# A change to a kernel

A Trainium2 kernel in raw Bass. Each change is traced through the code before it is run; then its result is given, and at the end why.

## The inputs

From the reference program:

~~~python
D_MODEL = 1024
BATCH = 1
SEQ = 1024
DEPTH = 1
DEC_BATCH = 8
DEC_SEQ = 1
PAST_LEN = 8192
PAGE_SIZE = 128
N_META = 16
RET_HEADS = 4
RET_HEAD_DIM = 128
RET_W = RET_HEADS * RET_HEAD_DIM
CONV_CH = D_MODEL - RET_W
CONV_WIDTH = 31
CHUNK = 128
ROPE_BASE = 10000.0
D_FF = ((8 * D_MODEL // 3 + 255) // 256) * 256
IN_COLS = 4 * RET_W + 2 * CONV_CH
EPS = 1e-6
kernel_name = "hymba_retnet_conformer_decode_step"
_drawn_inputs = setup_inputs
def setup_inputs(seed: int = 0) -> dict:
    key = jax.random.key(seed)
    ks = jax.random.split(key, 20)
    f32 = jnp.float32
    nrm = lambda k, shape, s: jax.random.normal(k, shape, f32) * s
    gain = lambda k: 1.0 + nrm(k, (DEPTH, D_MODEL), 0.05)
    return {
        "x_prompt": nrm(ks[0], (BATCH, SEQ, D_MODEL), 1.0),
        "x_sample": nrm(ks[1], (DEC_BATCH, DEC_SEQ, D_MODEL), 1.0),
        "state_ret": nrm(ks[2], (DEPTH, DEC_BATCH, RET_HEADS, RET_HEAD_DIM, RET_HEAD_DIM), 0.1),
        "state_conv": nrm(ks[3], (DEPTH, DEC_BATCH, CONV_WIDTH - 1, CONV_CH), 0.5),
        "meta_tokens": nrm(ks[4], (N_META, D_MODEL), 1.0),
        "norm_mix_pre": gain(ks[5]),
        "norm_mix_post": gain(ks[6]),
        "norm_ffn_pre": gain(ks[7]),
        "norm_ffn_post": gain(ks[8]),
        "w_in": nrm(ks[9], (DEPTH, D_MODEL, IN_COLS), D_MODEL ** -0.5),
        "conv_w": nrm(ks[10], (DEPTH, CONV_WIDTH, CONV_CH), CONV_WIDTH ** -0.5),
        "conv_b": nrm(ks[11], (DEPTH, CONV_CH), 0.02),
        "conv_ln_g": 1.0 + nrm(ks[12], (DEPTH, CONV_CH), 0.05),
        "conv_ln_b": nrm(ks[13], (DEPTH, CONV_CH), 0.02),
        "w_out": nrm(ks[14], (DEPTH, RET_W + CONV_CH, D_MODEL), (RET_W + CONV_CH) ** -0.5),
        "w_ffn_in": nrm(ks[15], (DEPTH, D_MODEL, 2 * D_FF), D_MODEL ** -0.5),
        "w_ffn_out": nrm(ks[16], (DEPTH, D_FF, D_MODEL), D_FF ** -0.5),
    }
def setup_inputs(seed=0):
    import zlib
    import numpy as np
    out = dict(_drawn_inputs(seed))
    spreads = {}
    factors = {'conv_ln_b': 4.899}
    for name, (base, spread) in spreads.items():
        noise = np.random.default_rng([zlib.crc32(name.encode()), seed]).standard_normal(out[name].shape)
        drawn = base * np.exp(spread * noise) if base else spread * noise
        out[name] = __import__('jax').numpy.asarray(drawn.astype(out[name].dtype))
    for name, factor in factors.items():
        out[name] = (out[name] * factor).astype(out[name].dtype)
    return out
~~~

## The kernel

This version passes the check below. Parts that the changes do not touch are left out, as marked.

~~~python
from contextlib import ExitStack
import concourse.bass as bass
from concourse import mybir
ALU = mybir.AluOpType
ACT = mybir.ActivationFunctionType
AX_X = mybir.AxisListType.X
F32 = mybir.dt.float32
F32R = mybir.dt.float32r
P = 128
D = 1024
SEQ = 1024
META = 16
NS = 8
# ... lines 14 to 18 left out
CW = 31
# ... lines 20 to 25 left out
T_OUT = SEQ + NS
TILES = SEQ // P
# ... lines 28 to 36 left out
SLOTS = 4
FRAW = 3
HALF = T_OUT // 2
# ... lines 40 to 54 left out
N_IN = 24
N_OUT = 8
TAPS = (CT - 1) * CW
OUT_TILES = [(i * P, P) for i in range(TILES)] + [(SEQ, NS)]
MIX_PRODUCTS = {8: (-7, -6, -5), 9: (-4, -3), 10: (-2, -1)}
OPERAND = (0, 4, 2, 3, 5, 1, 6)
LAST_ORDER = (5, 7, 3, 4, 6, 1, 8, 0, 2)
# ... lines 62 to 73 left out
def build(nc, x_prompt, x_sample, state_ret, state_conv, meta, n_mix_pre, n_mix_post, n_ffn_pre,
          n_ffn_post, w_in, conv_w, conv_b, ln_g, ln_b, w_out, w_ffn_in, w_ffn_out,
          tab, tab_mask, tab_rope,
          y_prompt, y_sample, ret_prompt, conv_prompt, ret_sample, conv_sample):
    ctx = ExitStack()
    with ctx:
        def at(name, shape, off, dt=F32):
            return nc.alloc_sbuf_tensor_at(name, shape, dt, offset=off)
        def sem(name):
            return ctx.enter_context(nc.semaphore(name))
        A = (nc.sbuf_base + 31) // 32 * 32
        half_in, half_out = KT * T_IN * 4, KT * T_OUT * 4
        B = A + 2 * half_in
        C = B + 2 * half_in
        CTAIL = C + SLOTS * 4096 + SLOTS * 8192
# ... lines 89 to 97 left out
        x1_f = [at("x1_f0", [P, 28, P], x1_at[1][0]),
                at("x1_f1", [P, 28, P], B + 4 * tile_b + 2 * T_OUT * 4 - 12 * P * 4)]
# ... lines 100 to 110 left out
        o_last = at("o_last", [P, 9, D], A)
# ... lines 112 to 123 left out
        w_keep = [at(f"w_keep{i}", [P, 2, D // 2], B + 4 * tile_b + SLOTS * T_OUT * 4 + i * 4096, F32R)
                  for i in range(KEEP)]
        ffn_acc = at("ffn_acc", [P, KT, T_OUT], B + 4 * tile_b)
# ... lines 127 to 129 left out
        act_lo = at("act_lo", [P, 4, HALF], B + 2 * T_OUT * 4, F32R)
        x0_at = B + 4 * tile_b + KT * T_OUT * 4
# ... lines 132 to 157 left out
        h_fin = [at(f"h_fin{t}", [P, D], CTAIL + 4096 * t if t < 5 else x0_at + 4096 * (t - 5)) for t in range(9)]
# ... lines 159 to 193 left out
        s_tab, s_tab2, s_x, s_misc, s_gpre = sem("tables_in"), sem("rotation_and_mask_in"), [sem(f"x_in{t}") for t in range(9)], sem("misc_in"), sem("gain_pre_then_gain_last_in")
        s_nh = sem("neg_half_set_then_u_pad_zeroed_then_gain_diagonal_built")
        s_ss, s_var, s_rstd, s_xs, s_xT, s_xhi, s_xlo = (sem(n) for n in (
            "x_then_ffn_sumsq", "x_then_ffn_var", "x_then_ffn_rstd", "x_scaled", "x_transposed_then_ffn_gained", "xn_hi_done", "xn_lo_done"))
        s_cwT, s_cw, s_scT, s_sp = (sem(n) for n in (
            "convw_transposed", "convw_copied", "sconv_transposed", "sample_conv_products"))
        raw_in = [sem(f"raw_in{r}") for r in range(SLOTS)]
        s_whi, s_wlo = sem("w_hi_done"), sem("w_lo_done")
        s_job = sem("in_job_done")
        s_ab, s_t1, s_vg = sem("ab_evacuated"), sem("qk_times_cos"), sem("vg_evacuated")
        s_glu, s_sw, s_rot = sem("glu_done"), sem("qk_swapped"), sem("qk_rotated")
        s_sws = sem("swapped_times_sin")
        s_kTt = sem("k_transposed")
        s_tap, s_ptap, s_pprod = sem("conv_tap_done"), sem("tile0_tap_summed"), sem("tile0_tap_product")
        s_ysd = sem("sample_conv_done")
        s_smT, s_smc, s_vs, s_vm, s_km = (sem(n) for n in (
            "small_rows_transposed", "conv_rows_copied", "v_sample_done", "v_meta_done", "k_meta_done"))
        s_vTt, s_S, s_vtok, s_ktok, s_st, s_O, s_kv, s_R, s_sq, s_red, s_ovar, s_orstd, s_on, s_oT, s_ret, s_rhi, s_rlo = (
            sem(n) for n in ("v_transposed", "scores_done", "v_tok_done", "k_tok_done", "scores_masked", "o_done",
                             "kv_done", "R_done", "o_squared", "o_sumsq", "o_var", "o_rstd", "o_normed",
                             "oT_done", "ret_out", "ret_hi", "ret_lo"))
        s_kcol, s_sgam, s_vbd = (sem(n) for n in (
            "k_sample_scaled", "state_decayed", "state_updated"))
        s_vout, s_vb = sem("v_sample_out"), [sem(f"v_sample_rows{r}") for r in range(2)]
        s_rp, s_cpout, s_csout = sem("ret_prompt_out"), sem("conv_prompt_out"), sem("conv_sample_out")
        s_yT, s_bn, s_lvar, s_lrstd, s_nm, s_yn, s_ynT, s_cs, s_chi, s_clo = (sem(n) for n in (
            "y_transposed", "bn_stats_and_aggr", "ln_var", "ln_rstd", "ln_shift", "y_normed",
            "yn_transposed", "conv_out", "conv_hi", "conv_lo"))
        s_state = [sem(f"state_in_then_out{i}") for i in range(H)]
        s_os, s_qsp, s_ossq, s_osvar, s_osr, s_osn, s_osb, s_osg, s_oshi, s_oslo = (
            sem(n) for n in ("os_done", "sample_q_spread", "os_sumsq", "os_var", "os_rstd", "os_normed", "os_back", "os_gated",
                             "os_hi", "os_lo"))
        s_wojob, s_wo = sem("out_job_done"), sem("out_evacuated")
        s_gains = sem("gains_in")
        s_h_in = [sem(f"h_in{r}") for r in range(3)]
        s_mT, s_mss, s_mvar, s_mr, s_mg, s_h, s_hss, s_hvar, s_hr, s_hs, s_hT, s_fhi, s_flo = (sem(n) for n in (
            "mix_transposed", "mix_sumsq", "mix_var", "mix_rstd", "mix_scaled", "h_done", "h_sumsq", "h_var",
            "h_rstd", "h_scaled", "h_transposed", "xf_hi_done", "xf_lo_done"))
        s_xa, s_xs32, s_xs14, s_shi, s_slo = (sem(n) for n in (
            "x_first_half_copied", "x_sums_3_2", "x_sums_1_4", "x_sums_hi", "x_sums_lo"))
        s_spill = [sem(f"h_spilled{r}") for r in range(3)]
        s_ysmp = sem("ffn_samples_copied")
        s_tail = sem("h_back_in")
        fraw_in = [sem(f"ffn_raw_in{r}") for r in range(FRAW)]
        s_T, s_ohi, s_olo, s_asum, s_plo = (sem(n) for n in (
            "ffn_w_sums", "ffn_w_hi", "ffn_w_lo", "ffn_act_sums", "ffn_w_lo_pool"))
        s_pd, s_s1, s_s2, s_s3, s_c21, s_sgb, s_c22, s_p2, s_sga, s_c12, s_p1 = (sem(n) for n in (
# ... lines 241 to 252 stand in the diff
            return TILE_ORDER.index(t)
        def pairs_before(t):
            return 0 if t < 2 else 1 if t == TILES else t // 2 + 1
        def mix_pair(t):
            return MIX_PAIR[t]
        def mix_group(i):
            return mix[0][:, :, :, 2 * P:2 * P + NS] if i == SAMPLES else mix[i][:, :, :, 0:2 * P]
        def mix_sources(i):
            return slice(META + MIX_TILES[i][0] * P, META + MIX_TILES[i][1] * P)
        def mixT(r):
            return qT[:, r // 2, META + r % 2 * (2 * P):META + (r % 2 + 1) * (2 * P)]
        def tok_jobs(t):
            return N_OUT + t - 1
        def subs_of(first, k):
            return (0, 1) if not first or k >= 7 else (0,) if k < 0 else (1,)
        def products(g, k, s, first):
            return k + 8 if first and k < 7 else 28 * g + 2 * k + s + 1
        def splits(g, k):
            return k + 8 if k < 0 else 18 * g + 1 + k
        def hi_splits(g, k):
            return k + 8 if k < 0 else 21 * g + 1 + k
        def w_ops_at(k, first, last):
            if first:
                return (k + AHEAD,) if k >= 7 else ()
            return (k + AHEAD,) if k + AHEAD < (14 if last else 20) else ()
        def lo_ready(eng, g, k, first=False):
            if k == 20:
                eng.wait_ge(s_plo, 3 * g + 1)
            elif k in (0, 1) and not first:
                eng.wait_ge(s_plo, 3 * g - 1 + k)
            else:
                eng.wait_ge(s_olo, splits(g, k))
        def part_of(k):
            if k < 0:
                return 0, k + 7
            e, p = divmod(k, 7)
            return e, DOWN_P[p] if e == 2 else p
        def raw_pair(e):
            return ((0, 1), (2, 0), (1, 2))[e]
        def tile_order(j):
            return (0, 2, 3, 1) if j == 6 else (0, 1, 2, 3)
# ... lines 294 to 296 left out
        def side(first):
            return ffn_acc[:, 0, HALF:T_OUT] if first else x_side
        def gate_1(first):
            return ffn_acc[:, 1, HALF:T_OUT] if first else e_sg[:, :]
        def sub_cols(s):
            return slice(s * SUBW[0], s * SUBW[0] + SUBW[s])
# ... lines 303 to 330 left out
        def x_block(t):
            if t < 4:
                c = slice(t // 2 * P, t // 2 * P + P)
                return x0_hi[:, :, c], x0_lo[:, :, c], x0_sum[:, :, c]
            if t < TILES:
# ... lines 336 to 338 left out
        def x_rows(t, src, first=True):
            if t < TILES:
# ... lines 341 to 365 left out
        def conv_cols(k):
            return slice(META + (k - 1) * P, META + k * P)
# ... lines 368 to 378 left out
        def _(sp):
# ... lines 380 to 389 left out
            def load_unit(r, cols, done):
                sp.wait_ge(s_wlo, done)
                sp.dma_start(raw[:, r, :].rearrange("p (k n) -> p k n", k=KT), cols).then_inc(raw_in[r], 16)
# ... lines 393 to 433 left out
                sp.wait_ge(s_job, 3 * N_IN - SLOTS + r + 1)
                sp.dma_start(wo_raw[:, r, :].rearrange("p (k n) -> p k n", k=KT),
                             w_out_v[:, :, r * P:(r + 1) * P]).then_inc(raw_in[r], 16)
            sp.wait_ge(s_vbd, NS)
            for i in range(H):
                sp.dma_start(ret_sample[0, :, i].rearrange("b d e -> d b e"), state_sb[:, i]).then_inc(s_state[i], 16)
            sp.wait_ge(s_state[3], 32)
            sp.wait_ge(s_os, SLOTS)
            load_unit(3, w_out_v[:, :, 3 * P:4 * P], N_IN + SLOTS)
            for r in range(3):
                sp.wait_ge(s_state[r], 32)
                sp.wait_ge(s_whi, N_IN + r + 1)
                load_unit(r, w_out_v[:, :, (SLOTS + r) * P:(SLOTS + r + 1) * P], N_IN)
            sp.wait_ge(s_R, TILES + 1)
            sp.dma_start(ret_prompt[0, 0].rearrange("h d e -> d h e"), R[:, TILES % 2]).then_inc(s_rp, 16)
            load_unit(3, w_out_v[:, :, 7 * P:8 * P], N_IN + 2 * SLOTS)
            sp.wait_ge(s_clo, len(CONV_ORDER))
            sp.wait_ge(s_rlo, len(MIX_TILES))
            sp.wait_ge(s_oslo, 1)
            sp.wait_ge(s_rp, 16)
            sp.dma_start(gain_mp[:, :], n_mix_post[0:1, :].to_broadcast([P, D])).then_inc(s_gains, 16)
            sp.dma_start(gain_fp[:, :], n_ffn_pre[0:1, :].to_broadcast([P, D])).then_inc(s_gains, 16)
            def load_h(o):
                t = TILE_ORDER[o]
                c0, n = OUT_TILES[t]
                src = x_prompt[0, c0:c0 + n, :] if t < TILES else x_sample[:, 0, :]
                sp.dma_start(h[o % 3][0:n, :], src).then_inc(s_h_in[o % 3], 16)
            def load_gate_up(slot, g, e, up):
                sp.dma_start(f_raw[:, slot, :].rearrange("p (k n) -> p k n", k=KT),
                             w_gu_v[:, :, bass.ds(g * (2 * P) + (e * P + up * DFF), P)]).then_inc(fraw_in[slot], 16)
            def load_down(slot, g, e):
                sp.dma_start(f_raw[:, slot, :],
                             w_ffn_out[0, bass.ds(g * (2 * P) + e * P, P), :]).then_inc(fraw_in[slot], 16)
            def load_down_half(slot, g, mh):
                sp.dma_start(f_raw[:, slot, :].rearrange("p (e n) -> p e n", e=2),
                             w_ffn_out[0, bass.ds(g * (2 * P), 2 * P), mh * (D // 2):(mh + 1) * (D // 2)].rearrange(
                                 "(e p) n -> p e n", p=P)).then_inc(fraw_in[slot], 16)
            sp.wait_ge(s_mT, 2)
            for o in range(3):
                load_h(o)
            load_gate_up(0, 0, 0, 0)
            load_gate_up(1, 0, 0, 1)
# ... lines 476 to 482 stand in the diff
                    load_h(o + 2)
            def ffn_loads(g, first=False, last=False):
                if not first:
                    sp.wait_ge(s_olo, splits(g - 1, 13))
                    load_gate_up(0, g, 0, 0)
                    sp.wait_ge(s_olo, splits(g - 1, 19))
                    load_gate_up(2, g, 1, 0)
                    sp.wait_ge(s_plo, 3 * g - 2)
                    load_gate_up(1, g, 0, 1)
                    sp.wait_ge(s_olo, splits(g, 5))
                    load_gate_up(0, g, 1, 1)
                    sp.wait_ge(s_olo, splits(g, 6))
                    if last:
                        load_down(1, g, 0)
                    else:
                        load_down_half(1, g, 0)
                else:
                    sp.wait_ge(s_olo, splits(0, 6))
                    load_gate_up(2, 0, 1, 0)
                    load_gate_up(0, 0, 1, 1)
                    load_down_half(1, 0, 0)
                sp.wait_ge(s_olo, splits(g, 12))
                if last:
                    load_down(2, g, 1)
                else:
                    load_down_half(2, g, 1)
            ffn_loads(0, first=True)
            with sp.Fori(1, NG - 1) as g:
                ffn_loads(g)
            ffn_loads(NG - 1, last=True)
            sp.wait_ge(s_pd, 28 * NG)
# ... lines 514 to 539 stand in the diff
            sp.wait_ge(s_csout, 32)
        @block.gpsimd
        def _(pool):
            g = nc.gpsimd
            def power(dst, src, wait, count, done):
                pool.wait_ge(wait, count)
                g.tensor_tensor(dst, src, nhalf[0:src.shape[0], 0:src.shape[1]], ALU.pow).then_inc(done, 1)
            g.memset(nhalf[:, :], -0.5).then_inc(s_nh, 1)
            g.memset(u[:, :, 0:UPAD], 0.0).then_inc(s_nh, 1)
            pool.wait_ge(s_nh, 1)
            for t in range(9):
                n = rows_of(t)
                power(st[0:n, 20 + t:21 + t], st[0:n, 10 + t:11 + t], s_var, t + 1, s_rstd)
                if t == 3:
                    pool.wait_ge(s_whi, 1)
                    g.tensor_tensor(w_lo[:, 0, :], raw[:, 0, :], w_hi[:, 0, :].bitcast(F32),
                                    ALU.subtract).then_inc(s_wlo, 1)
            def pool_tap(k):
                pool.wait_ge(s_pprod, k + 1)
                if k >= 2:
                    pool.wait_ge(s_ptap, k - 1)
                dst = u[:, 0, META:META + SEQ] if k == CW - 1 else cacc[:, 1, :]
                g.tensor_tensor(dst, cacc[:, 1, :], tapp[:, k % 2, :], ALU.add).then_inc(s_ptap, 1)
            for k in range(1, 18):
                pool_tap(k)
            pool.wait_ge(s_tab2, 2 * 16)
            for j in range(24):
                un, c = divmod(j, 3)
                c0, n = unit_chunks(8 + un)[c]
                dst = (qT if un < H else kT)[:, un % H, c0:c0 + n]
                sw = swp[:, j % 2, 0:n]
                pool.wait_ge(s_sw, 2 * (j + 1))
                g.tensor_tensor(sw, sw, rope[:, 1, c0:c0 + n], ALU.mult).then_inc(s_sws, 1)
                pool.wait_ge(s_sws, j + 1)
                pool.wait_ge(s_t1, CREDIT_AB + j + 1)
                g.tensor_tensor(dst, rc[:, j % 2, 0:n], sw, ALU.add).then_inc(s_rot, 1)
                if j % 2:
                    pool_tap(18 + j // 2)
            pool_tap(CW - 1)
            def ln_power(k):
                m = conv_rows(k)
                q = 80 + 3 * (k % 2)
# ... lines 582 to 599 left out
            for n in range(TILES):
# ... lines 601 to 609 left out
            def mix_power(o):
                n = OUT_TILES[TILE_ORDER[o]][1]
                power(st[0:n, 114 + o:115 + o], st[0:n, 105 + o:106 + o], s_mvar, o + 1, s_mr)
            def h_power(o):
                n = OUT_TILES[TILE_ORDER[o]][1]
                power(st[0:n, 141 + o:142 + o], st[0:n, 132 + o:133 + o], s_hvar, o + 1, s_hr)
            def x_sum_1(t):
                _, _, xs = x_block(t)
                pool.wait_ge(s_xs32, 2 * pairs_before(t) + 2)
                g.tensor_tensor(xs[:, 20:24], xs[:, 16:20], x_a[:, 0:4, 0:4 if t == TILES else P],
                                ALU.add).then_inc(s_xs14, 1)
            def x_sum_4(t):
                _, _, xs = x_block(t)
                pool.wait_ge(s_xs32, 2 * pairs_before(t) + 2)
                g.tensor_tensor(xs[:, 24:28], x_a[:, 4:8, 0:4 if t == TILES else P], xs[:, 16:20],
# ... lines 625 to 630 left out
            def first_sum(i):
# ... lines 632 to 636 left out
                elif i == 1:
                    pool.wait_ge(fraw_in[0], 16)
                    pool.wait_ge(s_T, 1)
                    g.tensor_tensor(t2, t3, gate[:, 0:half], ALU.add).then_inc(s_T, 1)
# ... lines 641 to 645 left out
            def w_sums(gg, e):
# ... lines 647 to 658 left out
                g.tensor_tensor(t2, t3, gate[:, 0:half], ALU.add).then_inc(s_T, 1)
# ... lines 660 to 685 left out
            def act_sum_5(gg, first):
                pool.wait_ge(s_p2, 4 * gg + 4)
                g.tensor_tensor(side(first), side(first), e_s3[:, :], ALU.add).then_inc(s_asum, 1)
# ... lines 689 to 697 left out
            def h_add(o):
                n = OUT_TILES[TILE_ORDER[o]][1]
                pool.wait_ge(s_mg, o + 1)
                pool.wait_ge(s_h_in[o % 3], 16 * (o // 3 + 1))
                g.tensor_tensor(h[o % 3][0:n, :], h[o % 3][0:n, :], m_sc[0:n, :], ALU.add).then_inc(s_h, 1)
# ... lines 703 to 730 left out
            x_sum_4(3)
            h_add(6)
            h_power(6)
            mix_power(7)
            x_sum_1(5)
            x_sum_4(5)
            h_add(7)
            h_power(7)
            mix_power(8)
            h_add(8)
            h_power(8)
            x_sum_1(7)
            x_sum_4(7)
            def ffn_group(gg, first=False):
                w_sums(gg, 1)
                act_lo_of(gg, 1, 0, e_s2[:, :])
                act_sum_3(gg, first)
                pool.wait_ge(s_asum, 4 * gg + 1)
                act_lo_of(gg, 2, 1, x_diff)
                w_sums(gg, 2)
                act_sum_4(gg)
                act_lo_of(gg, 3, 3, e_s3[:, :])
                pool.wait_ge(s_asum, 4 * gg + 2)
                act_lo_of(gg, 4, 2, x_diff)
                act_sum_5(gg, first)
                act_1(gg, first)
                act_sum_6(gg)
                w_op_lo(gg, 20)
                pool.wait_ge(s_asum, 4 * gg + 4)
                act_lo_of(gg, 5, 0, side(first))
                act_lo_of(gg, 6, 2, x_diff)
                w_sums(gg + 1, 0)
            ffn_group(0, first=True)
            with pool.Fori(1, NG - 1) as i:
                ffn_group(i)
            w_sums(NG - 1, 1)
            act_lo_of(NG - 1, 1, 1, e_s3[:, :])
            act_lo_of(NG - 1, 2, 0, e_s2[:, :])
            act_lo_of(NG - 1, 3, 3, e_s3[:, :])
            act_lo_of(NG - 1, 4, 2, e_s2[:, :])
            def out_power(o):
                n, q = OUT_TILES[LAST_ORDER[o]][1], 96 + 3 * o
# ... lines 773 to 782 stand in the diff
            out_power(0)
            for o in range(5):
# ... lines 785 to 793 stand in the diff
            act.dma_start(x_st[0:META, 0, :], meta[:, :]).then_inc(s_x[0], 16)
            act.dma_start(x_st[META:META + NS, 0, :], x_sample[:, 0, :]).then_inc(s_x[0], 16)
            act.sem_inc(s_ab, CREDIT_AB)
            act.sem_inc(s_vg, CREDIT_AB)
            act.sem_inc(s_wo, CREDIT_AB)
            def x_square(t):
                n = rows_of(t)
                act.wait_ge(s_x[t], 32 if t == 0 else 16)
                if t >= 1:
                    act.wait_ge(s_ss, t)
                s.activation(junk0[0:n, :], x_st[0:n, t, :], ACT.Square,
                             accum_out=st[0:n, t:t + 1]).then_inc(s_ss, 1)
            def x_hi(t):
                act.wait_ge(s_xT, t + 1)
                src = ps2[:, x_pair(t), :].rearrange("p (k n) -> p k n", k=KT)
                if t == 0:
                    s.copy(xn_hi[:, :, 0:META], src[:, :, 0:META])
                    s.copy(xn_hi[:, :, META + SEQ:T_IN], src[:, :, META:META + NS]).then_inc(s_xhi, 1)
                else:
                    c0 = META + (t - 1) * P
                    s.copy(xn_hi[:, :, c0:c0 + P], src).then_inc(s_xhi, 1)
            def w_split_hi(n):
                src = wo_raw if N_IN <= n < N_IN + 3 else raw
                dst = w2_hi if n >= N_IN + SLOTS else w_hi
                act.wait_ge(raw_in[n % SLOTS], 16 * (n // SLOTS + 1))
                m = n - SLOTS
                if 0 <= m < N_IN - SLOTS:
                    act.wait_ge(s_job, len(FIRST_JOBS) if m < 2 else 3 * (m + 1))
                if N_IN - SLOTS <= m < N_IN:
                    act.wait_ge(s_job, 3 * N_IN - SLOTS + m - (N_IN - SLOTS) + 1)
                elif m >= N_IN:
                    act.wait_ge(s_kv, TILES + 1)
                s.copy(dst[:, n % SLOTS, :], src[:, n % SLOTS, :]).then_inc(s_whi, 1)
            x_square(0)
            x_square(1)
            x_square(2)
            x_hi(0)
            x_square(3)
            x_hi(1)
            w_split_hi(0)
            x_hi(2)
            x_square(4)
# ... lines 836 to 855 left out
            for un in range(N_IN - SLOTS):
                if un != 1:
                    w_split_hi(un + LEADS)
                kind, r = divmod(un, 4)
                if un < 8:
                    kind, r = un % 2, un // 2
                for uu, c in unit_parts(un):
# ... lines 863 to 865 left out
                    if un == 0:
                        kind = uu
                    act.wait_ge(s_job, j + 1)
                    src = ps[:, in_bank(uu, c), 0:n]
                    if kind == 0:
                        s.copy(u[:, r, UPAD + c0:UPAD + c0 + n], src).then_inc(s_ab, 1)
                    elif kind == 1:
# ... lines 873 to 875 left out
                    elif kind <= 3:
# ... lines 877 to 950 left out
            def y_silu(k):
                m = conv_rows(k)
                act.wait_ge(s_ynT, k + 1)
                for ct in range(CT):
                    dst = u[:, ct, conv_cols(k)] if k else ys[:, ct, :]
                    s.activation(dst, ps[:, 7, ct * P:ct * P + m], ACT.Silu,
# ... lines 957 to 960 left out
            for n in range(TILES):
                if n == 6:
                    os_square()
                if n + 1 < TILES:
# ... lines 965 to 1018 left out
            def square(dst, src, n, acc, done):
                s.activation(dst, src.rearrange("p (k n) -> p k n", k=8), ACT.Square, scale=D ** -0.5,
                             accum_out=acc).then_inc(done, 1)
            def mean(dst, src, done):
                s.activation(dst, src, ACT.Identity, bias=t_sm[0:dst.shape[0], C_EPS:C_EPS + 1]).then_inc(done, 1)
            def mix_sum(o):
                t = TILE_ORDER[o]
                n = OUT_TILES[t][1]
# ... lines 1027 to 1034 left out
            def h_sum(o):
                n = OUT_TILES[TILE_ORDER[o]][1]
# ... lines 1037 to 1043 left out
            def x_rows_of(t):
                return ps2[:, 3, :].rearrange("p (k n) -> p k n", k=KT)[:, :, 0:4 if t == TILES else P]
            def x_first(t):
# ... lines 1047 to 1051 left out
                s.copy(x_a[:, :, 0:4 if t == TILES else P], x_rows_of(t)).then_inc(s_xa, 1)
# ... lines 1053 to 1111 left out
            def product_step(g, k, first, last=False):
# ... lines 1113 to 1115 left out
                if p == 0:
                    if e == 1:
                        if first:
                            for r in range(3):
                                act.wait_ge(s_spill[r], 48)
# ... lines 1121 to 1227 left out
            for o, t in enumerate(LAST_ORDER):
                n = OUT_TILES[t][1]
                act.wait_ge(s_fT, o + 1)
# ... lines 1231 to 1235 left out
        def _(dve):
# ... lines 1237 to 1239 left out
            def x_var(t):
                n = rows_of(t)
                dve.wait_ge(s_ss, t + 1)
                v.tensor_scalar(st[0:n, 10 + t:11 + t], st[0:n, t:t + 1], 1.0 / D, EPS,
                                ALU.mult, ALU.add).then_inc(s_var, 1)
# ... lines 1245 to 1270 left out
            def conv_tap(k):
# ... lines 1272 to 1275 left out
                if w == CW - 1:
                    dve.wait_ge(s_glu, 3 * (ct + 1))
                    v.tensor_scalar(tap_acc, win, cw[:, ct, w:w + 1], cw[:, ct, CW:CW + 1],
                                    ALU.mult, ALU.add).then_inc(s_tap, 1)
                else:
                    v.scalar_tensor_tensor(out=win if w == 0 else tap_acc, in0=win,
                                           scalar=cw[:, ct, w:w + 1], in1=tap_acc,
                                           op0=ALU.mult, op1=ALU.add).then_inc(s_tap, 1)
# ... lines 1284 to 1309 left out
            def sample_taps():
# ... lines 1311 to 1319 left out
                v.tensor_reduce(ysc[:, :, :], sprod[:, :, :, :], AX_X, ALU.add).then_inc(s_sp, 1)
                dve.wait_ge(s_sp, 9)
                v.tensor_tensor(ysc[:, :, :], ysc[:, :, :],
                                cw[:, :, CW:CW + 1].to_broadcast([P, CT, NS]), ALU.add).then_inc(s_sp, 1)
            tap = 0
            for un in range(N_IN - SLOTS):
# ... lines 1326 to 1328 left out
                kind, r = divmod(un, 4)
                if un < 8:
                    kind, r = un % 2, un // 2
                for c, (c0, n) in enumerate(unit_chunks(un)):
                    j = job_of(un, c)
                    jg = 3 * r + c
                    if kind == 1:
# ... lines 1336 to 1340 left out
                    elif kind in (2, 3):
# ... lines 1342 to 1349 left out
                    if un == 7 and c == 2:
                        dve.wait_ge(s_glu, 12)
                        dve.wait_ge(s_sp, 10)
                        for ct in range(CT):
                            v.scalar_tensor_tensor(out=ys[:, ct, :], in0=u[:, ct, UPAD + META + SEQ:UCOLS],
                                                   scalar=cw[:, ct, CW - 1:CW], in1=ysc[:, ct, :],
                                                   op0=ALU.mult, op1=ALU.add).then_inc(s_ysd, 1)
# ... lines 1357 to 1370 left out
            def state_update(b):
# ... lines 1372 to 1374 left out
                for hh in range(H):
                    sv = state_sb[:, hh, b, :]
                    ins = v.scalar_tensor_tensor(out=sv, in0=v_rows[:, b % 2, hh * DH:(hh + 1) * DH],
                                                 scalar=kcol[:, hh, b:b + 1], in1=sv, op0=ALU.mult, op1=ALU.add)
# ... lines 1379 to 1404 left out
            def os_var():
                dve.wait_ge(s_ossq, 1)
                v.tensor_scalar(st[0:H * NS, 60:61], st[0:H * NS, 59:60], 1.0 / DH, EPS,
                                ALU.mult, ALU.add).then_inc(s_osvar, 1)
# ... lines 1409 to 1417 left out
            def ln_stats(k):
# ... lines 1419 to 1427 left out
                v.tensor_scalar(st[0:m, q:q + 1], st[0:m, 79:80], 1.0, EPS, ALU.mult, ALU.add).then_inc(s_lvar, 1)
# ... lines 1429 to 1441 left out
            for n in range(TILES):
                if n + 1 < TILES:
# ... lines 1444 to 1454 left out
                v.tensor_reduce(st[:, 24:28], sqj[:, :, :], AX_X, ALU.add).then_inc(s_red, 1)
                dve.wait_ge(s_red, n + 1)
                v.scalar_tensor_tensor(out=st[:, 28:32], in0=st[:, 24:28], scalar=1.0 / DH,
                                       in1=t_sm[:, C_EPS:C_EPS + H], op0=ALU.mult, op1=ALU.add).then_inc(s_ovar, 1)
# ... lines 1459 to 1462 left out
                for hh in range(H):
                    ins = v.scalar_tensor_tensor(out=R[:, (n + 1) % 2, hh, :], in0=R[:, n % 2, hh, :],
                                                 scalar=gam[hh] ** P, in1=ps[:, 4, hh * DH:(hh + 1) * DH],
                                                 op0=ALU.mult, op1=ALU.add)
# ... lines 1467 to 1487 left out
            ret_out(TILES - 1)
# ... lines 1489 to 1491 left out
            def mix_scale(o):
                t = TILE_ORDER[o]
                n = OUT_TILES[t][1]
# ... lines 1495 to 1502 left out
            def h_scale(o):
                n = OUT_TILES[TILE_ORDER[o]][1]
# ... lines 1505 to 1512 left out
            def x_even_lo(t):
                xh, xl, _ = x_block(t)
                n = 4 if t == TILES else P
                dve.wait_ge(s_fhi, 2 * pairs_before(t) + (2 if t == TILES else 1))
# ... lines 1517 to 1519 left out
            def x_sum_3(t):
                _, _, xs = x_block(t)
                dve.wait_ge(s_xa, pairs_before(t) + 1)
                if t == TILES:
                    dve.wait_ge(s_fhi, 2 * pairs_before(t) + 2)
                dve.wait_ge(s_hT, place(t) + 1)
                v.tensor_tensor(xs[:, 12:16], x_a[:, 0:4, 0:4 if t == TILES else P],
# ... lines 1527 to 1538 left out
            def x_sums_lo(t, i):
                xh, xl, xs = x_block(t)
                q = slice(20, 28) if i else slice(12, 20)
# ... lines 1542 to 1549 left out
            def u2(g, e, first, k, last):
                for ss in subs_of(first, k):
# ... lines 1552 to 1560 left out
                    v.tensor_tensor(e_s2[:, c], ps[:, 4 + 2 * ss, 0:SUBW[ss]], e_s1[:, c], ALU.add).then_inc(s_s2, 1)
            def u3(g, e, first, k):
                for ss in subs_of(first, k):
                    c = sub_cols(ss)
                    dve.wait_ge(s_pd, products(g, k, ss, first))
                    v.tensor_tensor(e_s3[:, c], ps[:, 4 + 2 * ss, 0:SUBW[ss]], e_s1[:, c], ALU.add).then_inc(s_s3, 1)
            def gate2(g, e, first, k):
                for ss in subs_of(first, k):
                    c = sub_cols(ss)
                    dve.wait_ge(s_s3, 4 * g + 2 * e + ss + 1)
                    v.tensor_tensor(e_s1[:, c], ps[:, 5 + 2 * ss, 0:SUBW[ss]], e_s3[:, c], ALU.add).then_inc(s_c21, 1)
            def up2(g, e, first, k):
                for ss in subs_of(first, k):
# ... lines 1574 to 1577 left out
                    v.tensor_tensor(e_s3[:, c], ps[:, 1 + 2 * ss, 0:SUBW[ss]], e_s3[:, c], ALU.add).then_inc(s_c22, 1)
            def act2(g, e, first, k, last):
                dst = e_s3 if e or last else side(first)
                for ss in subs_of(first, k):
# ... lines 1582 to 1585 left out
                    v.tensor_tensor(dst[:, c], e_s3[:, c], e_s1[:, c], ALU.mult).then_inc(s_p2, 1)
            def up1(g, e, first, k):
                for ss in subs_of(first, k):
                    c = sub_cols(ss)
                    dve.wait_ge(s_pd, products(g, k, ss, first))
                    v.tensor_tensor(e_s2[:, c], ps[:, 1 + 2 * ss, 0:SUBW[ss]], e_s2[:, c], ALU.add).then_inc(s_c12, 1)
# ... lines 1592 to 1665 left out
            x_even_lo(6)
            w_op_lo(0, -2, True)
            w_op_lo(0, -1, True)
            u3(0, 0, True, -4)
            gate2(0, 0, True, -4)
            h_scale(8)
            up2(0, 0, True, -3)
            x_sums_lo(5, 1)
            x_sum_3(7)
            x_sum_2(7)
            x_odd_lo(7)
            x_sums_lo(7, 0)
            up1(0, 0, True, -1)
            act1(0, 0, True, -1)
            u2(0, 0, True, 1, False)
            x_sums_lo(7, 1)
            u3(0, 0, True, 3)
            gate2(0, 0, True, 3)
            up2(0, 0, True, 4)
            w_op_lo(0, 7, True)
            w_op_lo(0, 8, True)
            up1(0, 0, True, 6)
            act1(0, 0, True, 6)
            act2(0, 0, True, -3, False)
            w_op_lo(0, 9, True)
            w_op_lo(0, 10, True)
            w_op_lo(0, 11, True)
            w_op_lo(0, 12, True)
            act2(0, 0, True, 4, False)
            def out_var(o):
                n, q = OUT_TILES[LAST_ORDER[o]][1], 96 + 3 * o
                dve.wait_ge(s_ss, 9 + o + 1)
                v.tensor_scalar(st[0:n, q + 1:q + 2], st[0:n, q:q + 1], 1.0 / D, EPS,
                                ALU.mult, ALU.add).then_inc(s_var, 1)
            def out_scale(o):
                t = LAST_ORDER[o]
                n, q = OUT_TILES[t][1], 96 + 3 * o
                dve.wait_ge(s_gpre, 32)
                dve.wait_ge(s_rstd, 9 + o + 1)
                v.scalar_tensor_tensor(out=o_last[0:n, t, :], in0=ps2[0:n, Y_PAIRS[o], :],
                                       scalar=st[0:n, q + 2:q + 3],
                                       in1=g_last[0:n, :], op0=ALU.mult, op1=ALU.mult).then_inc(s_fsc, 1)
# ... lines 1708 to 1714 stand in the diff
                                       scalar=st[0:n, q + 2:q + 3], in1=h_fin[t][0:n, cols],
                                       op0=ALU.mult, op1=ALU.add).then_inc(s_yd, 1)
            def ffn_group(g, first=False):
                for k in range(7 if first else 0, 14):
                    product_step(g, k, first)
                up1(g, 1, first, 13)
                for j in range(7):
                    mh, nh = DOWN_QUADRANT[DOWN_P[j]]
                    for pos, i in enumerate(tile_order(j)):
                        dve.wait_ge(s_down, 28 * g + 4 * j + pos + 1)
                        a = ffn_acc[:, 4 * mh + i, nh * HALF:(nh + 1) * HALF].rearrange("p (a n) -> p a n", a=2)
                        if first and j < 4:
                            if j == 3 and i == 0:
                                dve.wait_ge(s_alo, 5)
                            v.tensor_copy(a, tile_banks(i)).then_inc(s_acc, 1)
                        else:
                            v.tensor_tensor(a, tile_banks(i), a, ALU.add).then_inc(s_acc, 1)
                for k in range(2, AHEAD):
                    w_op_lo(g + 1, k)
            def last_group(g):
                for k in range(14):
                    product_step(g, k, False, True)
                up1(g, 1, False, 13)
                act1(g, 1, False, 13)
                for j in range(24):
                    c, m = DOWN_ORDER[j // KT], j % KT
                    c0, n = DOWN_CHUNKS[c]
                    dve.wait_ge(s_down, ACC_LAST + j + 1)
                    a = ffn_acc[:, m, c0:c0 + n]
                    v.tensor_tensor(a, ps[:, 4 + j % 4, 0:n], a, ALU.add).then_inc(s_acc, 1)
                    if j == 2 * KT:
                        dve.wait_ge(s_acc, ACC_LAST + j)
                        for a in range(2):
                            ins = v.tensor_copy(y_smp[:, :, 4 * a:4 * a + 4],
                                                ffn_acc[:, :, a * HALF + 2 * P:a * HALF + 2 * P + 4])
                        ins.then_inc(s_ysmp, 1)
                    if j - 1 in Y_STEPS:
                        out_var(Y_STEPS.index(j - 1))
                    if j - 2 in Y_STEPS:
                        out_scale(Y_STEPS.index(j - 2))
            ffn_group(0, first=True)
            with dve.Fori(1, NG - 1) as i:
                ffn_group(i)
            last_group(NG - 1)
            out_var(6)
            out_var(7)
            out_scale(6)
            out_var(8)
# ... lines 1763 to 1771 stand in the diff
            tr = pe.transpose
            pe.wait_ge(s_tab, 16)
            def x_tile(t):
                n = rows_of(t)
                pe.wait_ge(s_xs, t + 1)
                if t == 2 or t >= 4:
                    pe.wait_ge(s_xlo, {2: 1, 4: 3, 5: 2}.get(t, t - 1))
                for k in range(KT):
                    ins = tr(ps2[:, x_pair(t), k * P:k * P + n], xs_st[0:n, t % 3, k * P:(k + 1) * P], ident[0:n, 0:n])
                ins.then_inc(s_xT, 1)
            def unit(r, c, c0, n, mhi, mlo):
                out = ps[:, in_bank(r, c), 0:n]
                for k in range(KT):
                    ins = three_pass(out, w_hi[:, r, k * P:(k + 1) * P], w_lo[:, r, k * P:(k + 1) * P],
                                     mhi[:, k, c0:c0 + n], mlo[:, k, c0:c0 + n], k == 0, k == KT - 1)
                return ins
            def project(g0, g1, before, credit, chunks, mhi, mlo, done, credit0=0):
                with pe.Fori(g0, g1) as g:
                    for r in range(SLOTS):
                        pe.wait_ge(s_wlo, SLOTS * g + SLOTS + r + 1)
                        for c, (c0, n) in enumerate(chunks):
                            if r < 2 and before is not None:
                                pe.wait_ge(before[0], before[1] + 3 * r + c + 1)
                            pe.wait_ge(credit, 3 * (SLOTS * (g - g0) + r) + c + 1 + credit0)
                            unit(r, c, c0, n, mhi, mlo).then_inc(done, 1)
            def first_job(un, c, tiles=9, k0=0, k1=KT):
                pe.wait_ge(s_wlo, SLOTS + un + 1)
                pe.wait_ge(s_xlo, tiles)
                if un >= 2:
                    pe.wait_ge(s_ab, CREDIT_AB + job_of(un - 2, c) + 1)
                c0, n = IN_CHUNKS[c]
                for k in range(k0, k1):
                    ins = three_pass(ps[:, in_bank(un, c), 0:n], w_hi[:, un, k * P:(k + 1) * P],
                                     w_lo[:, un, k * P:(k + 1) * P], xn_hi[:, k, c0:c0 + n], xn_lo[:, k, c0:c0 + n],
                                     k == 0, k == KT - 1)
                if k1 == KT:
                    ins.then_inc(s_job, 1)
            def keep_busy(n):
                for _ in range(n):
                    tr(ps[:, 1, 0:P], ident, ident)
            for t, n in enumerate((24, 2, 6, 8)):
                keep_busy(n)
# ... lines 1814 to 1870 left out
            def load_chunk(n):
                c = slice(META + n * P, META + (n + 1) * P)
# ... lines 1873 to 1896 left out
            def o_back(n):
                c = slice(META + n * P, META + (n + 1) * P)
                pe.wait_ge(s_on, n + 1)
                pe.wait_ge(s_ktok, min(n + 3, TILES))
# ... lines 1901 to 1933 left out
            def out_job(r):
# ... lines 1935 to 1942 left out
                elif r == 2:
                    pe.wait_ge(s_vtok, TILES)
                elif r == 4:
                    pe.wait_ge(s_st, TILES)
# ... lines 1947 to 1949 left out
                for k in range(KT):
                    kc = slice(k * P, (k + 1) * P)
# ... lines 1952 to 1964 left out
            for n in range(TILES):
                c = slice(META + n * P, META + (n + 1) * P)
                if n + 1 < TILES:
# ... lines 1968 to 2002 left out
            y_back(TILES)
            out_job(4)
            o_back(TILES - 1)
# ... lines 2006 to 2008 left out
            def out_tok(t, second):
# ... lines 2010 to 2012 left out
                if second:
                    if t == 2:
                        pe.wait_ge(s_cs, CT * (TILES + 1))
# ... lines 2016 to 2022 left out
                for k in range(KT):
                    kc = slice(k * P, (k + 1) * P)
# ... lines 2025 to 2027 left out
            def mix_back(t):
                pair = mix_pair(t)
                if t == 0:
                    pe.wait_ge(s_wo, CREDIT_AB + N_OUT - 1)
                    pe.wait_ge(s_R, TILES + 1)
                    pe.wait_ge(s_oslo, 1)
                elif t == 1:
                    pe.wait_ge(s_ret, TILES)
                for r in range(N_OUT):
                    if t == 0 and r == N_OUT - 1:
                        pe.wait_ge(s_wo, CREDIT_AB + N_OUT)
                    src = smix[:, r, :] if t == TILES else mixT(r)[:, t * P:(t + 1) * P]
                    ins = tr(ps2[0:OUT_TILES[t][1], pair, r * P:(r + 1) * P], src, ident)
                ins.then_inc(s_mT, 1)
            def h_back(t):
                n = OUT_TILES[t][1]
# ... lines 2044 to 2054 left out
            def product(g, k, first):
# ... lines 2056 to 2058 left out
                for ss in subs_of(first, k):
# ... lines 2060 to 2089 left out
                    for kk in range(4):
                        q = 4 * OPERAND[p] + kk
                        kc = slice(kk * P, (kk + 1) * P)
# ... lines 2093 to 2135 left out
            def out_tile(o):
                t = LAST_ORDER[o]
                n = OUT_TILES[t][1]
                pe.wait_ge(s_acc, ACC_LAST + (8 if o < 3 else 16 if o < 7 else 24))
                if o >= 2:
                    used = [q for q in range(o) if Y_PAIRS[q] == Y_PAIRS[o]]
                    if used:
                        pe.wait_ge(s_fsc, used[-1] + 1)
                if t == TILES:
                    pe.wait_ge(s_ysmp, 1)
                for k in range(KT):
                    if t < TILES:
# ... lines 2148 to 2151 left out
                ins.then_inc(s_fT, 1)
            def down_product(g, j):
# ... lines 2154 to 2158 left out
                for i in tile_order(j):
# ... lines 2160 to 2164 left out
                    kc = slice(i * P, (i + 1) * P)
                    for n in range(2):
                        c = slice(n * QUAD, (n + 1) * QUAD)
# ... lines 2168 to 2204 left out
            def gain_tile(o, k0=0, k1=KT):
                t = LAST_ORDER[o]
                n = OUT_TILES[t][1]
# ... lines 2208 to 2244 left out
def kernel(**inputs):
# ... lines 2246 to 2254 left out
    for name, a in arrays.items():
        args.append(nc.dram_tensor(name, a.shape, F32, kind="ExternalInput").ap())
    for i, shape in enumerate(_OUTS):
        args.append(nc.dram_tensor(f"out_{i}", shape, F32, kind="ExternalOutput").ap())
# ... lines 2259 to 2261 left out
~~~

## The check

Each version is built for the chip and then run in the instruction-level simulator with its race detector on. The run must end, and the outputs must be finite and agree with the reference within bounds. A version can fail by a data race, a semaphore race, a deadlock, NaN or inf, wrong values, a read of memory that it has not written, or a refusal by the build. The simulator fills memory that was never written with NaN and refuses most reads of bytes that still belong to an earlier tile.

## Change 1, to the kernel above

~~~diff
--- before.py
+++ after.py
@@ -241,12 +241,14 @@
             "ffn_products_done", "p1_copied", "u2_done", "u3_done", "gate2_done", "gate2_silu", "up2_done",
             "act2_done", "gate1_silu", "up1_done", "act1_done"))
         s_ahi, s_alo, s_down, s_acc = (sem(n) for n in ("act_hi_done", "act_lo_done", "down_done", "acc_added"))
-        s_fT, s_fsc, s_y = (sem(n) for n in (
-            "ffn_transposed", "ffn_scaled", "y_done"))
-        s_yd, s_yout = sem("y_done_vector"), sem("y_out")
+        s_fT, s_fsc = sem("ffn_transposed"), sem("ffn_scaled")
+        s_yd, s_yout = sem("y_done"), sem("y_out")
+        s_yadd = sem("y_added_in_dram")
         block = ctx.enter_context(nc.Block())
-        h_scr = nc.dram_tensor("h_scratch", [T_OUT, D], F32, kind="Internal").ap()
         v_scr = nc.dram_tensor("v_scratch", [NS, RW], F32, kind="Internal").ap()
+        def y_rows(t, cols=slice(0, D)):
+            c0, n = OUT_TILES[t]
+            return y_prompt[0, c0:c0 + n, cols] if t < TILES else y_sample[:, 0, cols]
         def half_of(t):
             return (t % 2) * HALF + t // 2 * P + (4 if t // 2 >= 2 else 0)
         def place(t):
@@ -476,7 +478,7 @@
             for o, t in enumerate(TILE_ORDER):
                 c0, n = OUT_TILES[t]
                 sp.wait_ge(s_h, o + 1)
-                sp.dma_start(h_scr[c0:c0 + n, :], h[o % 3][0:n, :]).then_inc(s_spill[o % 3], 16)
+                sp.dma_start(y_rows(t), h[o % 3][0:n, :]).then_inc(s_spill[o % 3], 16)
                 if 1 <= o and o + 2 < 9:
                     sp.wait_ge(s_hs, o)
                     sp.wait_ge(s_spill[(o - 1) % 3], 16 * ((o - 1) // 3 + 1))
@@ -514,26 +516,16 @@
             for r in range(3):
                 sp.wait_ge(s_spill[r], 3 * 16)
             sp.dma_start(g_last[:, :], n_ffn_post[0:1, :].to_broadcast([P, D])).then_inc(s_gpre, 16)
-            for t in LAST_ORDER:
-                c0, n = OUT_TILES[t]
-                sp.dma_start(h_fin[t][0:n, :], h_scr[c0:c0 + n, :]).then_inc(s_tail, 16)
-            def store(t, cols):
-                c0, n = OUT_TILES[t]
-                dst = y_prompt[0, c0:c0 + n, cols] if t < TILES else y_sample[:, 0, cols]
-                sp.dma_start(dst, o_last[0:n, t, cols]).then_inc(s_yout, 16)
-            for o in range(5):
-                sp.wait_ge(s_y, o + 1)
-                store(LAST_ORDER[o], slice(0, D))
+            for t in LAST_ORDER[7:]:
+                sp.dma_start(h_fin[t][:, :], y_rows(t)).then_inc(s_tail, 16)
             sp.wait_ge(s_yd, 1)
-            store(LAST_ORDER[7], slice(0, D))
+            sp.dma_start(y_rows(LAST_ORDER[7]), o_last[:, LAST_ORDER[7], :]).then_inc(s_yout, 16)
             for i in range(2):
+                cols = slice(i * 512, (i + 1) * 512)
                 sp.wait_ge(s_yd, 2 + i)
-                store(LAST_ORDER[8], slice(i * 512, (i + 1) * 512))
-            sp.wait_ge(s_y, 6)
-            store(LAST_ORDER[5], slice(0, D))
-            sp.wait_ge(s_yd, 4)
-            store(LAST_ORDER[6], slice(0, D))
-            sp.wait_ge(s_yout, 10 * 16)
+                sp.dma_start(y_rows(LAST_ORDER[8], cols), o_last[:, LAST_ORDER[8], cols]).then_inc(s_yout, 16)
+            sp.wait_ge(s_yout, 3 * 16)
+            sp.wait_ge(s_yadd, 7 * 16)
             for i in range(H):
                 sp.wait_ge(s_state[i], 32)
             sp.wait_ge(s_cpout, 16)
@@ -773,10 +765,10 @@
                 power(st[0:n, q + 2:q + 3], st[0:n, q + 1:q + 2], s_var, 9 + o + 1, s_rstd)
             def out_add(o):
                 t = LAST_ORDER[o]
-                n = OUT_TILES[t][1]
-                pool.wait_ge(s_tail, 9 * 16)
                 pool.wait_ge(s_fsc, o + 1)
-                g.tensor_tensor(o_last[0:n, t, :], o_last[0:n, t, :], h_fin[t][0:n, :], ALU.add).then_inc(s_y, 1)
+                pool.dma_start(y_rows(t), o_last[0:OUT_TILES[t][1], t, :], accum_op=ALU.add).then_inc(s_yadd, 16)
+            for r in range(3):
+                pool.wait_ge(s_spill[r], 48)
             pool.wait_ge(s_gpre, 32)
             g.tensor_tensor(g_diag[:, :, :], g_last[:, :].rearrange("p (k n) -> p k n", k=KT),
                             ident.unsqueeze(1).to_broadcast([P, KT, P]), ALU.mult).then_inc(s_nh, 1)
@@ -785,9 +777,10 @@
                 out_power(o + 1)
                 out_add(o)
             out_power(6)
+            out_add(5)
             out_power(7)
+            out_add(6)
             out_power(8)
-            out_add(5)
         @block.scalar
         def _(act):
             s = nc.scalar
@@ -1708,7 +1701,7 @@
             def out_finish(o, cols, count):
                 t = LAST_ORDER[o]
                 n, q = OUT_TILES[t][1], 96 + 3 * o
-                dve.wait_ge(s_tail, 9 * 16)
+                dve.wait_ge(s_tail, 2 * 16)
                 dve.wait_ge(s_rstd, 9 + o + 1)
                 dve.wait_ge(s_xT, 9 + count)
                 v.scalar_tensor_tensor(out=o_last[0:n, t, cols], in0=ps2[0:n, GAIN_PAIRS[o], cols],
@@ -1763,9 +1756,6 @@
             out_finish(7, slice(0, D), 1)
             out_finish(8, slice(0, 512), 2)
             out_finish(8, slice(512, D), 2)
-            t = LAST_ORDER[6]
-            dve.wait_ge(s_fsc, 7)
-            v.tensor_tensor(o_last[0:NS, t, :], o_last[0:NS, t, :], h_fin[t][0:NS, :], ALU.add).then_inc(s_yd, 1)
         @block.tensor
         def _(pe):
             mm = nc.tensor.matmul
~~~

### Trace

1. The hunks, in order.
- Semaphores: `s_y` and `h_scr` go; `s_yadd` and `y_rows(t, cols)` arrive, the latter naming rows of `y_prompt` or `y_sample`.
- Spill: `h[o % 3]` goes to `y_rows(t)`, still on `s_spill[o % 3]`.
- SP tail: reloads only `LAST_ORDER[7:]` = tiles 0 and 2 on `s_tail`; three stores on `s_yout`; final waits `s_yout` 48, `s_yadd` 112.
- Pool `out_add`: becomes an accumulating DMA from `o_last` into `y_rows(t)`; three `s_spill` waits added.
- Pool order: `out_add(5)` and new `out_add(6)` move between the powers.
- DVE `out_finish`: `s_tail` threshold 144 becomes 32.
- DVE: the sample add (fourth `s_yd` increment) goes.

2. Semaphore space. One removed, one added; the count is unchanged.

3. Spill shapes. For t < 8, `y_prompt[0, c0:c0+128, :]` is [128, 1024], matching `h[o%3][0:128, :]`. For t = 8, `y_sample[:, 0, cols]` is [8, 1024], matching n = 8. Nine tiles over three slots give 3 × 16 = 48 per `s_spill[r]`, the value of the existing `act.wait_ge(s_spill[r], 48)`. Can two spills on one semaphore be in flight together? Spill o−1 is awaited in trip o when 1 ≤ o ≤ 6, covering spills 0 to 5; spill o+3 on the same slot is issued after that. Spills 6, 7, 8 are the last on their slots. The nine destinations are disjoint rows.

4. Reload. Does `sp.dma_start(h_fin[t][:, :], y_rows(t))` read landed rows? SP first passes `sp.wait_ge(s_spill[r], 3 * 16)` for all r, the full count, so the reads follow the spills. Tiles 0 and 2 have 128 rows; `h_fin[t]` is [P, D]. Two DMAs give `s_tail` = 32, and the only printed waiter is `dve.wait_ge(s_tail, 2 * 16)`, the full total; the pool wait on 144 is removed. The SBUF destinations were already written at this point, behind `sp.wait_ge(s_pd, 28 * NG)`.

5. New write-after-read in DRAM: tiles 0 and 2 are read and then overwritten in the same rows. The store of tile 0 waits `s_yd` ≥ 1, incremented by `out_finish(7)` after its wait on `s_tail` 32. Both reloads are complete by then. Tile 2 halves wait 2 and 3, later still, and write disjoint columns 0:512 and 512:1024. `s_yd` now has three increments from one engine, and the wait for 4 left with the removed add. `s_yout` receives 3 × 16 = 48, as awaited.

6. Legality of the accumulate. The Trainium skill, "DMA: Bandwidth & Descriptors", states that per-element accumulate is available only from the GpSimd queue; `pool.dma_start` is that queue. Source is SBUF fp32, destination DRAM fp32, no cast, no transpose, no PSUM. Each destination element is named once. The DRAM side is rows of 4 KiB, 128 rows for a prompt tile and 8 for the sample tile. On the spelling `accum_op` and on any per-descriptor size handling for a local accumulate, the Trainium skill does not say.

7. Who writes the accumulate's destination first? The spill of step 3, under the names `y_prompt` and `y_sample`. The same page warns that an accumulate loses data beside any other access to its bytes unless the earlier DMA's semaphore is awaited. Pool runs `pool.wait_ge(s_spill[r], 48)` for r = 0, 1, 2 before the first `out_add`, so the rows hold h and not NaN. Tiles accumulated: o = 0..6 give 5, 7, 3, 4, 6, 1, 8. SP's reloads and stores touch 0 and 2 only. The sets are disjoint, and each tile is accumulated exactly once, so seven DMAs in flight share no byte.

8. Source of the accumulate. `out_scale(o)` writes `o_last[0:n, t, :]` and increments `s_fsc`; `pool.wait_ge(s_fsc, o + 1)` precedes the DMA. `s_fsc` comes from DVE alone: six calls inside `last_group` (implied by `out_var(6)` following it; `Y_STEPS` is left out), then `out_scale(6)` makes 7, agreeing with the removed `dve.wait_ge(s_fsc, 7)`. Does anything rewrite those slices while the DMA reads? `out_finish` writes `o_last[:, 0]` and `o_last[:, 2]`, other 4 KiB slices. The in-place adds into `o_last` are gone, so each of the seven slices has one writer and one reader.

9. Cycle test on the new pool order: power(0); power(1), add(0); … power(5), add(4); power(6), add(5), power(7), add(6), power(8).
- add(5) needs `s_fsc` 6 from `out_scale(5)`, which needs `s_rstd` 15 from power(5), already issued.
- power(6) needs `s_var` 16 from `out_var(6)`, after `last_group`.
- power(7) needs `s_var` 17 from `out_var(7)`, which precedes `out_scale(6)` on DVE and needs `s_ss` 17.
- add(6) needs `s_fsc` 7: `out_scale(6)` waits `s_rstd` 16 from power(6), issued earlier on pool.
- power(8) now sits behind add(6). `out_scale(6)` precedes `out_var(8)` on DVE and needs nothing from power(8), so `s_fsc` 7 arrives first; `out_var(8)` then releases power(8), and `out_finish(8)` gets `s_rstd` 18.
- PE `out_tile` waits `s_fsc` up to `used[-1] + 1`, fed by DVE work that depends only on earlier powers.
No edge points back. ACT's tail and `gain_tile` are partly left out; the diff does not alter them.

10. The added pool waits on `s_spill` 48. SP issues the last spill after `s_h` 9, from `h_add(8)`, long before pool's tail. They are met on arrival.

11. Waits that left with removed blocks. Pool's `s_tail` wait guarded reads of `h_fin`, which pool no longer makes. It also implied the spills were done, and the explicit waits replace that. `out_power` writes `st` columns 98 + 3o behind `s_var`, as before. SP's waits on `s_y` guarded stores now deleted; completion of those rows is covered by `sp.wait_ge(s_yadd, 7 * 16)`, seven DMAs × 16 = 112, the only wait and the full count. No printed line still names `s_y` or `h_scr`.

12. Neighbours on pool. Each DMA lies between two `power` instructions on `st`; in SBUF the DMA reads `o_last` only. Descriptor generation may stall behind DVE port use, a delay and not a fault.

13. Values. Before: `o_last + h_fin` in fp32. After: spilled h plus `o_last` in fp32 at the destination, the same two addends. Tiles 0 and 2 keep the fused path and overwrite their rows fully: 0:D, and 0:512 plus 512:1024. All nine tiles end with h plus the scaled FFN output.

14. Weighing. Counts match on `s_spill`, `s_tail`, `s_yd`, `s_yout` and `s_yadd`; no cycle was found. The riskiest new access is the read-modify-write `pool.dma_start(y_rows(t), ..., accum_op=ALU.add)` on rows written by SP's spills, closed by `pool.wait_ge(s_spill[r], 48)`; next is the overwrite of tiles 0 and 2 after their reload, closed by `dve.wait_ge(s_tail, 2 * 16)` through `s_yd`. The remaining risk is a build refusal of the accumulate form, which no printed line indicates. The forecast is a pass.

Verdict before the run: it passes the check (chance of passing: 82 in 100).

### Result

The version passed the check. It also gave the right result on a Trainium2 chip.

## Why change 1 passed

A near version failed with a semaphore race:

~~~text
SemaphoreRace: SP (I-430) increments semaphore 254:y_out from 112 to 128 and is not ordered after Pool (I-9012)'s wait for it >= 112, which can be met by Pool (I-1098) (incremented it to 64), Pool (I-1102) (incremented it to 80), Pool (I-1106) (incremented it to 96), Pool (I-1110) (incremented it to 112) and also by Pool (I-1102) (incremented it to 80), Pool (I-1106) (incremented it to 96), Pool (I-1110) (incremented it to 112) and this update: on hardware the wait may pass after either.
~~~

From that version to this one:

~~~diff
--- before.py
+++ after.py
@@ -244,4 +244,5 @@
         s_fT, s_fsc = sem("ffn_transposed"), sem("ffn_scaled")
         s_yd, s_yout = sem("y_done"), sem("y_out")
+        s_yadd = sem("y_added_in_dram")
         block = ctx.enter_context(nc.Block())
         v_scr = nc.dram_tensor("v_scratch", [NS, RW], F32, kind="Internal").ap()
@@ -524,5 +525,6 @@
                 sp.wait_ge(s_yd, 2 + i)
                 sp.dma_start(y_rows(LAST_ORDER[8], cols), o_last[:, LAST_ORDER[8], cols]).then_inc(s_yout, 16)
-            sp.wait_ge(s_yout, 10 * 16)
+            sp.wait_ge(s_yout, 3 * 16)
+            sp.wait_ge(s_yadd, 7 * 16)
             for i in range(H):
                 sp.wait_ge(s_state[i], 32)
@@ -765,5 +767,5 @@
                 t = LAST_ORDER[o]
                 pool.wait_ge(s_fsc, o + 1)
-                pool.dma_start(y_rows(t), o_last[0:OUT_TILES[t][1], t, :], accum_op=ALU.add).then_inc(s_yout, 16)
+                pool.dma_start(y_rows(t), o_last[0:OUT_TILES[t][1], t, :], accum_op=ALU.add).then_inc(s_yadd, 16)
             for r in range(3):
                 pool.wait_ge(s_spill[r], 48)
~~~

The new accumulating DMA, `pool.dma_start(y_rows(t), ..., accum_op=ALU.add)`, needs landed rows before it and an unambiguous completion count after it. `pool.wait_ge(s_spill[r], 48)` gives the first. `.then_inc(s_yadd, 16)` gives the second: `s_yadd` counts Pool's seven accumulates alone (7 × 16 = 112), `s_yout` SP's three stores alone (3 × 16 = 48).

In the near version all ten DMAs incremented `s_yout`. Its printed wait, `sp.wait_ge(s_yout, 10 * 16)`, is the full 160 and is not the one blamed. The message names a Pool wait, I-9012, for `y_out` >= 112. No printed line writes it; 112 equals Pool's seven increments, so it is likely an unprinted wait for Pool's own DMAs. SP's store I-430 is ordered neither after it nor after the increments that it counts, so that store can fill the count while an accumulate is still in flight.

The rule, from the message: a wait must be met by one set of increments only. The Trainium skill, "DMA: Bandwidth & Descriptors", agrees: with a shared semaphore, another DMA's completions can fill the count early. Before the change all ten `s_yout` increments came from SP. No chip run of the near version is shown.

The trace in hindsight. One index in step 3 is false: the next spill on the slot of spill o−1 is spill o+2, not o+3. Its conclusion stands, because spill o+2 is issued in trip o+2, after the wait in trip o. Steps 7 and 11 decided it: the spill waits before the first accumulate, and `s_yadd` awaited at 112 with Pool as its only source. Step 5 recounts: three `s_yd` increments, `s_yout` 48. The trace checked both totals but never asked why the two queues need separate semaphores; step 11's "the only wait" holds for printed lines, while the near message shows an unprinted Pool wait at 112. Steps 8 and 9 rested on left-out lines (`Y_STEPS`, ACT's tail, `gain_tile`). The result settles step 6's doubt: the build accepts `accum_op`, and the chip run gave right values.

To carry over. When a store moves from the SP queue to an accumulating DMA on the GpSimd queue, check that its completion semaphore is incremented from that queue alone, even if the printed wait is for the full total, and that the earlier writes to its rows are awaited in full.
